# A change to a kernel

A Trainium2 kernel in Tile for eight cores. Each change is traced through the code before it is run; then its result is given, and at the end why.

## The reference

~~~python
import jax, jax.numpy as jnp
from jax import lax
import numpy as np
D_MODEL = 1024
BATCH = 1
SEQ = 512
DEPTH = 2
GRID_W = 64
NA_WIN_ROWS = 8
NA_WIN_COLS = 16
NA_HEADS = 16
NA_HEAD_DIM = D_MODEL // NA_HEADS
MLA_HEADS = 16
MLA_Q_RANK = 384
MLA_KV_RANK = 256
MLA_NOPE = 64
MLA_ROPE = 32
MLA_V = 64
ROPE_BASE = 10000.0
Q_BLOCK = 128
PLE_DIM = 256
EPS = 1e-6
N_MIXERS = 2
N_A = (DEPTH + 1) // 2
N_B = DEPTH // 2
kernel_name = "hybrid_natten_mla_encoder"
def rmsnorm(x, g):
    xf = x.astype(jnp.float32)
    y = xf * lax.rsqrt(jnp.mean(xf * xf, axis=-1, keepdims=True) + EPS)
    return (y * g.astype(jnp.float32)).astype(x.dtype)
def rope_tables(seq, dim):
    inv = 1.0 / (ROPE_BASE ** (jnp.arange(0, dim, 2, dtype=jnp.float32) / dim))
    ang = jnp.arange(seq, dtype=jnp.float32)[:, None] * inv[None, :]
    return jnp.cos(ang), jnp.sin(ang)
def apply_rope(x, cos, sin):
    x1, x2 = jnp.split(x, 2, axis=-1)
    c = cos[None, :, None, :].astype(x.dtype)
    s = sin[None, :, None, :].astype(x.dtype)
    return jnp.concatenate([x1 * c - x2 * s, x1 * s + x2 * c], axis=-1)
def neighbourhood_attention(q, k, v, rpb):
    B, S, H, dh = q.shape
    rows = S // GRID_W
    kr = min(NA_WIN_ROWS, rows)
    kc = NA_WIN_COLS
    qg = q.reshape(B, rows, GRID_W, H, dh)
    kg = k.reshape(B, rows, GRID_W, H, dh)
    vg = v.reshape(B, rows, GRID_W, H, dh)
    cols = jnp.arange(GRID_W)
    col_start = jnp.clip(cols - kc // 2, 0, GRID_W - kc)
    col_idx = col_start[:, None] + jnp.arange(kc)[None, :]
    col_off = col_idx - cols[:, None] + (NA_WIN_COLS - 1)
    scale = dh ** -0.5
    def row_block(r):
        rs = jnp.clip(r - kr // 2, 0, rows - kr)
        q_r = lax.dynamic_index_in_dim(qg, r, axis=1, keepdims=False)
        k_band = lax.dynamic_slice_in_dim(kg, rs, kr, axis=1)
        v_band = lax.dynamic_slice_in_dim(vg, rs, kr, axis=1)
        k_win = k_band[:, :, col_idx]
        v_win = v_band[:, :, col_idx]
        row_off = rs + jnp.arange(kr) - r + (NA_WIN_ROWS - 1)
        bias = rpb[:, row_off[:, None, None], col_off[None, :, :]]
        bias = bias.transpose(0, 2, 1, 3).astype(jnp.float32)
        s = jnp.einsum('bwhd,biwjhd->bhwij', q_r, k_win).astype(jnp.float32) * scale
        s = (s + bias[None]).reshape(B, H, GRID_W, kr * kc)
        pr = jax.nn.softmax(s, axis=-1).reshape(B, H, GRID_W, kr, kc).astype(v.dtype)
        return jnp.einsum('bhwij,biwjhd->bwhd', pr, v_win)
    o = lax.map(row_block, jnp.arange(rows))
    return o.transpose(1, 0, 2, 3, 4).reshape(B, S, H, dh)
def block_attention(q, k, v):
    B, S, H, dqk = q.shape
    nb = S // Q_BLOCK
    qb = q.reshape(B, nb, Q_BLOCK, H, dqk).transpose(1, 0, 2, 3, 4)
    scale = dqk ** -0.5
    def one(qblk):
        s = jnp.einsum('bqhd,bkhd->bhqk', qblk, k).astype(jnp.float32) * scale
        pr = jax.nn.softmax(s, axis=-1).astype(v.dtype)
        return jnp.einsum('bhqk,bkhd->bqhd', pr, v)
    o = lax.map(one, qb)
    return o.transpose(1, 0, 2, 3, 4).reshape(B, S, H, v.shape[-1])
def mixer_na(xn, w_in, rpb, w_out):
    B, S, _ = xn.shape
    hd = NA_HEADS * NA_HEAD_DIM
    q, k, v, z = jnp.split(xn @ w_in, 4, axis=-1)
    shp = (B, S, NA_HEADS, NA_HEAD_DIM)
    o = neighbourhood_attention(q.reshape(shp), k.reshape(shp), v.reshape(shp), rpb)
    return (o.reshape(B, S, hd) * jax.nn.silu(z)) @ w_out
def mixer_mla(xn, w_in, q_norm, w_qb, kv_norm, w_kvb, w_out):
    B, S, _ = xn.shape
    H = MLA_HEADS
    c_q, c_kv, k_rope, z = jnp.split(
        xn @ w_in, [MLA_Q_RANK, MLA_Q_RANK + MLA_KV_RANK, MLA_Q_RANK + MLA_KV_RANK + MLA_ROPE], axis=-1)
    cos, sin = rope_tables(S, MLA_ROPE)
    q = (rmsnorm(c_q, q_norm) @ w_qb).reshape(B, S, H, MLA_NOPE + MLA_ROPE)
    q_nope, q_pe = jnp.split(q, [MLA_NOPE], axis=-1)
    q_pe = apply_rope(q_pe, cos, sin)
    kv = (rmsnorm(c_kv, kv_norm) @ w_kvb).reshape(B, S, H, MLA_NOPE + MLA_V)
    k_nope, v = jnp.split(kv, [MLA_NOPE], axis=-1)
    k_pe = apply_rope(k_rope[:, :, None, :], cos, sin)
    k = jnp.concatenate([k_nope, jnp.broadcast_to(k_pe, (B, S, H, MLA_ROPE))], axis=-1)
    q = jnp.concatenate([q_nope, q_pe], axis=-1)
    o = block_attention(q, k, v)
    return (o.reshape(B, S, H * MLA_V) * jax.nn.silu(z)) @ w_out
def setup_float32(seed: int = 0) -> dict:
    key = jax.random.key(0)
    ks = jax.random.split(key, 20)
    f32 = jnp.float32
    def w(k, shape, fan_in):
        return jax.random.normal(k, shape, f32) * fan_in ** -0.5
    def gain(k, shape):
        return 1.0 + 0.05 * jax.random.normal(k, shape, f32)
    na_in = 4 * NA_HEADS * NA_HEAD_DIM
    mla_in = MLA_Q_RANK + MLA_KV_RANK + MLA_ROPE + MLA_HEADS * MLA_V
    return {
        "x": jax.random.normal(ks[0], (BATCH, SEQ, D_MODEL), f32),
        "p": jax.random.normal(ks[1], (DEPTH, BATCH, SEQ, PLE_DIM), f32),
        "norm_g": gain(ks[2], (DEPTH, D_MODEL)),
        "na_w_in": w(ks[3], (N_A, D_MODEL, na_in), D_MODEL),
        "na_rpb": 0.1 * jax.random.normal(ks[4], (N_A, NA_HEADS, 2 * NA_WIN_ROWS - 1, 2 * NA_WIN_COLS - 1), f32),
        "na_w_out": w(ks[5], (N_A, NA_HEADS * NA_HEAD_DIM, D_MODEL), NA_HEADS * NA_HEAD_DIM),
        "mla_w_in": w(ks[6], (N_B, D_MODEL, mla_in), D_MODEL),
        "mla_q_norm": gain(ks[7], (N_B, MLA_Q_RANK)),
        "mla_w_qb": w(ks[8], (N_B, MLA_Q_RANK, MLA_HEADS * (MLA_NOPE + MLA_ROPE)), MLA_Q_RANK),
        "mla_kv_norm": gain(ks[9], (N_B, MLA_KV_RANK)),
        "mla_w_kvb": w(ks[10], (N_B, MLA_KV_RANK, MLA_HEADS * (MLA_NOPE + MLA_V)), MLA_KV_RANK),
        "mla_w_out": w(ks[11], (N_B, MLA_HEADS * MLA_V, D_MODEL), MLA_HEADS * MLA_V),
        "ple_norm": gain(ks[12], (DEPTH, D_MODEL)),
        "ple_w_gate": w(ks[13], (DEPTH, D_MODEL, D_MODEL), D_MODEL),
        "ple_w_proj": w(ks[14], (DEPTH, PLE_DIM, D_MODEL), PLE_DIM),
        "final_norm": gain(ks[15], (D_MODEL,)),
    }
def reference_float32(x, p, norm_g, na_w_in, na_rpb, na_w_out, mla_w_in, mla_q_norm, mla_w_qb,
              mla_kv_norm, mla_w_kvb, mla_w_out, ple_norm, ple_w_gate, ple_w_proj, final_norm):
    for i in range(DEPTH):
        xn = rmsnorm(x, norm_g[i])
        j = i // N_MIXERS
        if i % N_MIXERS == 0:
            y = mixer_na(xn, na_w_in[j], na_rpb[j], na_w_out[j])
        else:
            y = mixer_mla(xn, mla_w_in[j], mla_q_norm[j], mla_w_qb[j],
                          mla_kv_norm[j], mla_w_kvb[j], mla_w_out[j])
        h = x + y
        gate = jax.nn.sigmoid(rmsnorm(h, ple_norm[i]) @ ple_w_gate[i])
        x = h + gate * (p[i] @ ple_w_proj[i])
    return rmsnorm(x, final_norm)
_drawn_inputs = setup_float32
def setup_float32(seed=0):
    import zlib
    import numpy as np
    out = dict(_drawn_inputs(seed))
    spreads = {}
    factors = {'norm_g': 6.554, 'na_rpb': 8.0, 'mla_q_norm': 8.0, 'mla_kv_norm': 8.0, 'ple_norm': 99.981}
    for name, (base, spread) in spreads.items():
        noise = np.random.default_rng([zlib.crc32(name.encode()), seed]).standard_normal(out[name].shape)
        drawn = base * np.exp(spread * noise) if base else spread * noise
        out[name] = __import__('jax').numpy.asarray(drawn.astype(out[name].dtype))
    for name, factor in factors.items():
        out[name] = (out[name] * factor).astype(out[name].dtype)
    return out
def setup_inputs():
    return {k: jnp.asarray(v).astype(jnp.bfloat16) for k, v in setup_float32(0).items()}
def reference(**inputs):
    out = reference_float32(**{k: v.astype(jnp.float32) for k, v in inputs.items()})
    return jax.tree.map(lambda v: v.astype(jnp.bfloat16), out)
~~~

## The kernel

This version passes the check below. Parts that the changes do not touch are left out, as marked.

~~~python
import numpy as np
from concourse.replica_groups import get_cc_xor_peer_info
from concourse import mybir
import concourse.bass as bass
BF = mybir.dt.bfloat16
F32 = mybir.dt.float32
F16 = mybir.dt.float16
F32R = mybir.dt.float32r
A = mybir.AluOpType
ACTF = mybir.ActivationFunctionType
AX = mybir.AxisListType
ET = mybir.EngineType
GROUPS = [list(range(8))]
EPS = 1e-6
SC = 96.0 ** -0.5
def input_shard_spec():
    c8 = ("core_a", "core_b", "hbm")
    return {
        "p": (None, None, c8, None),
        "na_rpb": (None, c8, None, None),
        "mla_w_qb": (None, None, c8),
        "mla_w_kvb": (None, None, c8),
    }
ALIAS = {
    "xall": "xT", "wo1": "wr", "wg1": "xw",
    "h1": "h0", "hp1": "hp", "th1": "gs", "t3": "t1", "x2": "hpg",
    "sz1": "zs", "z1t": "zth", "ph1": "rB", "ob": "th", "hg1": "hg",
    "q1_0": "qz0", "q1_1": "qz1", "k1_0": "kTp", "k1_1": "zf", "v1": "vTp", "go": "gz",
    "oall": "wcl", "kraw0": "dlo", "kraw1": "dhi", "D": "BM", "pj1": "wk4",
}
def _tables():
    import ml_dtypes
    bf = ml_dtypes.bfloat16
    ident = np.eye(128, dtype=np.float32)
    rev = ident[::-1].copy()
    mask = np.zeros((128, 3, 32), np.float32)
    for ti, b in enumerate((0, 1, 3)):
        for pr in range(128):
            col = 16 * b + 15 - pr % 16
            st = min(max(col - 8, 0), 48)
            for cc in range(32):
                kc = 16 * b - 8 + cc
                if not (st <= kc < st + 16):
                    mask[pr, ti, cc] = -1e9
    pos = np.arange(512, dtype=np.float32)
    inv = (1.0 / (10000.0 ** (np.arange(0, 32, 2, dtype=np.float32) / 32))).astype(np.float32)
    ang = pos[:, None] * inv[None, :]
    c, s = np.cos(ang).T, np.sin(ang).T
    cs = np.concatenate([c, c, -s, s], 0)
    cs = (np.concatenate([cs, cs], 0) / 16).astype(np.float16)
    bfc = np.concatenate([ident, rev, mask.reshape(128, 96)], 1).astype(bf)
    c32 = np.concatenate([c, c], 0)
    s32 = np.concatenate([-s, s], 0)
    csk = np.stack([np.tile(c32, (4, 1)), np.tile(s32, (4, 1))], 1).astype(np.float32)
    return bfc, cs, csk
def kernel(tc, ins, outs):
# ... lines 57 to 61 left out
    out = outs[0]
    sync, act, dve, pool, pe = nc.sync, nc.scalar, nc.vector, nc.gpsimd, nc.tensor
    def after(inst, dep):
        tc.add_manual_dep(inst.ins, dep.ins.name,
                          mybir.DependencyInfo(mybir.DependencyClass.Sync, mybir.DependencyReason.DATA), reason="gate")
    with tc.sbuf_pool(name="sb", bufs=1) as P, tc.psum_pool(name="ps", bufs=1) as PS, \
            tc.manual_schedule(engines={ET.PE, ET.DVE, ET.Activation, ET.Pool, ET.SP}):
        def T(shape, dt, name, bufs=1):
            return P.tile(shape, dt, name=name, tag=ALIAS.get(name, name), bufs=bufs)
        def ptile(tag, bufs):
            return lambda shape, name, dt=F32: PS.tile(shape, dt, name=name, tag=tag, bufs=bufs)
        mmps, tpps, sps, smps = ptile("mm", 2), ptile("tp", 2), ptile("s", 2), ptile("sm", 2)
        wz = T([128, 512], BF, "warm")
        dve.memset(wz[:], 0.0)
        one1 = T([1, 1], F32, "one1")
        dve.memset(one1[:], 1.0)
        rpT = T([128, 2, 249], BF, "rpT")
        dve.memset(rpT[:], 0.0)
        epst = T([128, 1], F32, "epst")
        dve.memset(epst[:], EPS)
        dum = T([1, 1], F32, "dum")
        mh = T([128, 1], F32, "mh")
        dve.memset(mh[:], -0.5)
        def table(func):
            act.activation(dum[:], one1[:], func)
        table(ACTF.Sqrt)
        def warm(n, ps=None, cols=512):
            if ps is None:
                ps = smps([128, 512], "fill")
            for _ in range(n):
                pe.matmul(ps[:, 0:cols], lhsT=wz[:, 0:128], rhs=wz[:, 0:cols], start=True, stop=True)
        x = ins["x"][0]
        bfc = T([128, 352], BF, "bfc")
        xw = T([128, 8192], BF, "xw")
        xt = [xw[:, 1024 * t:1024 * t + 1024] for t in range(4)]
        wb = [xw[:, 4096 + 1024 * j:5120 + 1024 * j].rearrange("p (k n) -> p k n", k=8) for j in range(4)]
        grow = T([37, 128], BF, "grow")
        sync.dma_start(out=xt[0], in_=x[0:128, :])
        sync.dma_start(out=bfc[:], in_=bfc_d[:, :])
        sync.dma_start(out=grow[0:16, :], in_=ins["norm_g"].rearrange("i (k p) -> (i k) p", p=128))
        for t in range(1, 4):
            sync.dma_start(out=xt[t], in_=x[128 * t:128 * t + 128, :])
        pid = sync.partition_id()
        w_in = ins["na_w_in"][0].rearrange("(k p) n -> p k n", p=128)
        rpb = ins["na_rpb"]
        def window(h, a, n, b, m, lo, hi):
            sync.dma_start(out=rpT[16 * a + b:16 * (a + n - 1) + b + m, h, lo:hi],
                           in_=bass.AP(rpb, 465 * h - 8 + 31 * a + b + lo, [[31, n], [1, m], [1, hi - lo]]))
        for j in range(4):
            for s in range(2):
                sync.dma_start(out=wb[j][:, 4 * s:4 * s + 4, :],
                               in_=w_in[:, 4 * s:4 * s + 4, bass.ds(pid * 128 + 1024 * j, 128)])
            if j == 1:
                window(0, 1, 7, 0, 16, 0, 249)
                window(1, 0, 7, 0, 16, 0, 249)
                window(0, 0, 1, 0, 8, 8, 249)
                window(0, 0, 1, 8, 8, 0, 249)
                window(1, 7, 1, 0, 8, 0, 249)
                window(1, 7, 1, 8, 8, 0, 241)
        xo = T([64, 1024], BF, "xo")
        sync.dma_start(out=xo[:], in_=x[bass.ds(pid * 64, 64), :])
        po = T([64, 2, 256], BF, "po")
        sync.dma_start(out=po[:], in_=ins["p"][:, 0].rearrange("i t c -> t i c"))
        sync.dma_start(out=grow[16:32, :], in_=ins["ple_norm"].rearrange("i (k p) -> (i k) p", p=128))
        sync.dma_start(out=grow[32:35, :], in_=ins["mla_q_norm"][0].rearrange("(k p) -> k p", p=128))
        sync.dma_start(out=grow[35:37, :], in_=ins["mla_kv_norm"][0].rearrange("(k p) -> k p", p=128))
        def loadw(src, kt, n, name, split, gate=None):
            t = T([128, kt, n], BF, name)
            v = src.rearrange("(k p) n -> p k n", p=128)
            st = kt // split
            for s in range(split):
                i = sync.dma_start(out=t[:, s * st:(s + 1) * st, :], in_=v[:, s * st:(s + 1) * st, :])
                if gate is not None and s == 0:
                    after(i, gate)
            return t
        w1v = ins["mla_w_in"][0].rearrange("(k p) n -> p k n", p=128)
        pj0 = loadw(ins["ple_w_proj"][0], 2, 1024, "pj0", 2)
        wkr = T([128, 8, 32], BF, "wkr")
        sync.dma_start(out=wkr[:], in_=w1v[:, :, 640:672])
        wo0 = loadw(ins["na_w_out"][0], 8, 1024, "wo0", 8)
        wg0 = T([128, 8, 1024], BF, "wg0")
        wg0v = ins["ple_w_gate"][0].rearrange("(k p) n -> p k n", p=128)
        NG = 4
        for s in range(NG):
            sync.dma_start(out=wg0[:, s, :], in_=wg0v[:, s, :])
        idb, rev = bfc[:, 0:128], bfc[:, 128:256]
        maskc = bfc[:, 256:352].rearrange("p (t c) -> p t c", t=3)
        warm(5)
        gps = smps([128, 16], "gps", BF)
        pe.transpose(gps[:], grow[0:16, :], idb[0:16, 0:16])
        gT0 = T([128, 16], F32, "gT0")
        dve.tensor_copy(gT0[:], gps[:])
        zf = T([128, 640], F32, "zf")
        qz = [T([128, 512], F32R, f"qz{h}") for h in range(2)]
# ... lines 156 to 158 left out
        ones16 = T([128, 128], F16, "ones16")
        idf = T([128, 128], F32, "idf")
        onesf = T([128, 128], F32, "onesf")
        onesr = T([128, 128], F32R, "onesr")
        pool.memset(zf[:], 0.0)
        pool.memset(ones16[:], 1.0)
        pool.memset(onesf[:], 1.0)
        pool.tensor_copy(qz[0][64:128, :], zf[64:128, 0:512])
        pool.tensor_copy(qz[1][0:64, :], zf[0:64, 0:512])
        pool.tensor_copy(kTp[:].rearrange("p a b -> p (a b)"), zf[:])
        pool.memset(vTp[:], 0.0)
        pool.tensor_copy(onesr[:], onesf[:])
        pool.tensor_copy(id16[:], idb)
        pool.tensor_copy(idf[:], idb)
        ss = T([128, 4], F32, "ss")
        xT = T([128, 8, 512], F32R, "xT")
        wra = T([128, 4, 8, 128], F32R, "wr")
        wr = [wra[:, j] for j in range(4)]
        qp = mmps([128, 512], "qp")
        for t in range(4):
            jk = T([128, 1024], BF, "junk", bufs=2)
            act.activation(jk[:], xt[t], ACTF.Square, accum_out=ss[:, t:t + 1])
            tp = tpps([128, 8, 128], f"xtp{t}", BF)
            for k in range(8):
                pe.transpose(tp[:, k, :], xt[t][:, 128 * k:128 * k + 128], idb)
            if t in (1, 2):
                warm(2, qp)
            for lo, hi in (((0, 4), (4, 8)) if t == 0 else ((0, 8),)):
                dve.tensor_tensor(xT[:, lo:hi, 128 * t:128 * t + 128], tp[:, lo:hi],
                                  gT0[:, lo:hi].unsqueeze(2).broadcast_to([128, hi - lo, 128]), A.mult)
        rt = T([128, 4], F32, "rt")
        act.activation(rt[:], ss[:], ACTF.Sqrt, scale=1.0 / 1024, bias=epst[:])
        table(ACTF.Exp)
        rstd = T([128, 4], F32, "rstd")
        dve.reciprocal(rstd[:], rt[:])
        rhi = T([128, 4], F32R, "rhi")
        rlo = T([128, 4], F32, "rlo")
        dve.tensor_copy(rhi[:], rstd[:])
        dve.tensor_tensor(rlo[:], rstd[:], rhi[:], A.subtract)
        dhi = T([128, 4, 128], F32R, "dhi")
        dlo = T([128, 4, 128], F32R, "dlo")
        BM = T([128, 3, 2, 2, 8, 16], BF, "BM")
        for j in (0, 1):
            for k4 in range(4):
                pool.tensor_copy(wr[j][:, 2 * k4:2 * k4 + 2, :], wb[j][:, 2 * k4:2 * k4 + 2, :])
        CL = 0.125
        NP = ((0, 64), (64, 0))
        rB = T([128, 512], F32, "rB")
        r3d = rB[:].rearrange("p (r c) -> p r c", r=8)
        gT = T([128, 37], F32, "gT")
        gTc = T([128, 5], F32, "gTc")
        xoT = T([128, 8, 64], F16, "xoT")
        pT = T([128, 2, 2, 64], BF, "pT")
        pleB0 = T([128, 8, 64], F16, "pleB0")
        g1B = T([128, 8, 64], F16, "g1B")
        pleB1 = T([128, 8, 64], F16, "pleB1")
        wk4 = T([128, 8, 2, 128], BF, "wk4")
        pair = T([128, 64], F32, "pair")
        csx = T([128, 2, 512], F16, "csx")
        selz = T([128, 2, 128], F32, "selz")
        selb = T([128, 2, 128], F32R, "selb")
        vt = T([128, 5, 128], F16, "vt")
        zs = T([128, 512], F32, "zs")
        zth = T([128, 512], F32, "zth")
        sz = T([128, 512], F32, "sz")
        gz = T([128, 512], F16, "gz")
        o0 = T([128, 8, 64], F16, "o0")
        ccA = tc.collective(replica_groups=GROUPS, shared_outs=[o0[:]], sems=1)
        cA = ccA.__enter__()
        N = {n: [None] * 4 for n in ("S", "nm", "Pm", "rs", "ri", "di", "tp", "PT", "OT")}
        X = {}
        def proj(ps, j, ks=range(8), lo=0, hi=512):
            for k in ks:
                pe.matmul(ps[:, lo:hi], lhsT=wr[j][:, k, :], rhs=xT[:, k, lo:hi], start=(k == 0), stop=(k == 7))
        proj(qp, 0, lo=0, hi=256)
        proj(qp, 0, lo=256, hi=512)
        kp = mmps([128, 512], "kp")
        def n_dhi():
            dve.tensor_tensor(dhi[:], idf[:].unsqueeze(1).broadcast_to([128, 4, 128]),
                              rhi[:].unsqueeze(2).broadcast_to([128, 4, 128]), A.mult)
            for t in range(2):
                act.mul(dlo[:, t, :], idf[:], rlo[:, t:t + 1])
            dve.tensor_tensor(dlo[:, 2:4], idf[:].unsqueeze(1).broadcast_to([128, 2, 128]),
                              rlo[:, 2:4].unsqueeze(2).broadcast_to([128, 2, 128]), A.mult)
        def n_ka():
            proj(kp, 1, range(5, 8))
        def n_kb():
            proj(kp, 1, range(0, 5))
        def n_rBmm():
            X["rBp"] = smps([128, 512], "rBp")
            for e, d in enumerate((dhi, dlo)):
                pe.matmul(X["rBp"][:], lhsT=onesr[:], rhs=d[:].rearrange("p t c -> p (t c)"), start=(e == 0), stop=(e == 1))
        def n_rB():
            act.copy(rB[:], X["rBp"][:])
        def n_qz(h):
            sl = slice(64 * h, 64 * h + 64)
            dve.tensor_tensor(qz[h][sl].rearrange("p (b r c) -> p b r c", b=4, r=8),
                              qp[sl, :].rearrange("p (r b c) -> p b r c", r=8, b=4),
                              rB[sl, :].rearrange("p (r b c) -> p b r c", r=8, b=4), A.mult)
        def n_kT():
            dve.scalar_tensor_tensor(kTp[:, :, 8:72], kp[:].rearrange("p (r c) -> p r c", r=8), 0.125, r3d, A.mult, A.mult)
        def castw(j, i, eng):
            if eng == "ACT":
                act.copy(wr[j][:, 4 * i:4 * i + 4, :], wb[j][:, 4 * i:4 * i + 4, :])
            else:
                for k in (2 * i, 2 * i + 1):
                    pool.tensor_copy(wr[j][:, 2 * k:2 * k + 2, :], wb[j][:, 2 * k:2 * k + 2, :])
        def n_w2(i):
            castw(2, i, "ACT")
        def n_w3(i):
            castw(3, i, "ACT")
        def n_gp():
            X["gp"] = smps([128, 37], "gps2", BF)
            pe.transpose(X["gp"][:], grow[:], idb[0:37, 0:37])
        def n_gT():
            dve.tensor_copy(gT[:], X["gp"][:])
        def n_gTc():
            dve.tensor_scalar(gTc[:], gT[:, 32:37], CL, None, A.mult)
        def n_xo():
            X["xo"] = tpps([128, 8, 64], "xop", BF)
            for k in range(8):
                pe.transpose(X["xo"][:, k, :], xo[:, 128 * k:128 * k + 128], idb[0:64, 0:64])
        def n_xoT():
            act.copy(xoT[:], X["xo"][:])
        def n_pt():
            X["pt"] = tpps([128, 2, 2, 64], "ptp", BF)
            for i in range(2):
                for k in range(2):
                    pe.transpose(X["pt"][:, i, k, :], po[:, i, 128 * k:128 * k + 128], idb[0:64, 0:64])
        def n_pT():
            dve.tensor_scalar(pT[:], X["pt"][:], 0.5, None, A.mult)
        def n_B(th):
            ty, h = divmod(th, 10)
            base = rpT[:, h, :]
            for hf in range(2):
                tv = bass.AP(base.tensor, base.offset + 16 * hf, [list(base.ap[0]), [31, 8], [1, 16]])
                pool.tensor_tensor(BM[:, ty, h, hf], tv,
                                   maskc[:, ty, 16 * hf:16 * hf + 16].unsqueeze(1).broadcast_to([128, 8, 16]), A.add)
        def gain(t, c0):
            pool.tensor_copy(t[:], gT[:, c0:c0 + 8].unsqueeze(2).broadcast_to([128, 8, 64]))
        def n_pb0():
            gain(pleB0, 16)
        def n_g1B():
            gain(g1B, 8)
        def n_pb1():
            gain(pleB1, 24)
        def rope_cols(o, n, sc):
            wk4v = wk4[:].rearrange("p k m (e c) -> p k m e c", e=4)
            pool.tensor_copy(wk4v[:, :, o // 128, :, o % 128:o % 128 + n],
                             wkr[:, :, sc:sc + n].unsqueeze(2).broadcast_to([128, 8, 4, n]))
        def n_wk4a():
            rope_cols(0, 32, 0)
        def n_wk4b():
            rope_cols(128, 16, 16)
        def n_wk4c():
            rope_cols(144, 16, 0)
        def n_pair():
            pool.tensor_tensor(pair[:], idf[:, 0:64], idf[:, 64:128], A.add)
        def n_csx():
            pool.memset(csx[0:64, 0, :], 1.0 / 16)
            pool.memset(csx[64:128, 1, :], 1.0 / 16)
        def n_sel():
            pool.memset(selz[:], 0.0)
            for h in range(2):
                n0, p0 = NP[h]
                pool.memset(selz[0:64, h, n0:n0 + 64], 1.0)
                pool.memset(selz[64:128, h, p0:p0 + 64], 1.0)
            pool.tensor_copy(selb[:], selz[:])
        def n_S(b):
            S = N["S"][b] = (sps if b < 2 else smps)([128, 2, 256], f"S{b}")
            for h in range(2):
                pe.matmul(S[:, h, :], lhsT=rev, rhs=BM[:, (0, 1, 1, 2)[b], h].rearrange("p a b c -> p (a b c)"), start=True, stop=False)
                pe.matmul(S[:, h, :], lhsT=qz[h][:, 128 * b:128 * b + 128],
                          rhs=kTp[:, :, 16 * b:16 * b + 32].rearrange("p r (f c) -> p f r c", f=2), start=False, stop=True)
        def n_m(b):
            N["nm"][b] = T([128, 2], F32, "nm", bufs=4)
            dve.tensor_reduce(N["nm"][b][:], N["S"][b][:], AX.X, A.max, negate=True)
        def n_e(b):
            N["Pm"][b] = T([128, 2, 256], F16, "Pm", bufs=3)
            N["rs"][b] = T([128, 2], F32, "rs", bufs=4)
            for h in range(2):
                act.activation(N["Pm"][b][:, h, :], N["S"][b][:, h, :], ACTF.Exp, bias=N["nm"][b][:, h:h + 1], scale=1.0,
                               accum_out=N["rs"][b][:, h:h + 1])
        def n_r(b):
            N["ri"][b] = T([128, 2], F32, "ri", bufs=4)
            dve.reciprocal(N["ri"][b][:], N["rs"][b][:])
        def n_d(b):
            N["di"][b] = T([128, 2, 128], F16, "di", bufs=3)
            (dve if b in (0, 1) else pool).tensor_tensor(
                N["di"][b][:], id16[:].unsqueeze(1).broadcast_to([128, 2, 128]),
                N["ri"][b][:].unsqueeze(2).broadcast_to([128, 2, 128]), A.mult)
        def n_t(b):
            tp = N["tp"][b] = tpps([128, 2, 2, 128], f"ptp{b}")
            for h in range(2):
                for hf in range(2):
                    pe.matmul(tp[:, h, hf, :], lhsT=N["Pm"][b][:, h, 128 * hf:128 * hf + 128], rhs=N["di"][b][:, h, :],
                              start=True, stop=True)
        def n_P(b):
            N["PT"][b] = T([128, 2, 2, 128], F16, "PT", bufs=3)
            if b in (2,):
                dve.tensor_copy(N["PT"][b][:], N["tp"][b][:])
            else:
                act.copy(N["PT"][b][:], N["tp"][b][:])
        def n_O(b):
            OT = N["OT"][b] = (mmps if b < 2 else sps)([128, 128], f"OT{b}")
            for hf in range(2):
                for h in range(2):
                    pe.matmul(OT[64 * h:64 * h + 64, :], lhsT=vt[:, b + hf, 64 * h:64 * h + 64],
                              rhs=N["PT"][b][:, h, hf, :], start=(hf == 0), stop=(hf == 1))
        def n_g(b):
            X["g"] = dve.scalar_tensor_tensor(gz[:].rearrange("p (r c) -> p r c", r=8)[:, :, 16 * b:16 * b + 16],
                                              N["OT"][b][:].rearrange("p (r c) -> p r c", r=8), 0.5,
                                              sz[:].rearrange("p (r c) -> p r c", r=8)[:, :, 16 * b:16 * b + 16], A.mult, A.mult)
        def n_va():
            X["vp"] = mmps([128, 512], "vp")
            proj(X["vp"], 2, range(0, 4))
        def n_vb():
            proj(X["vp"], 2, range(4, 8))
        def n_vT():
            v3d = X["vp"][:].rearrange("p (r c) -> p r c", r=8)
            dve.tensor_tensor(vTp[:, 1:4], v3d[:, :, 8:56].rearrange("p r (t c) -> p t r c", t=3),
                              r3d[:, :, 8:56].rearrange("p r (t c) -> p t r c", t=3), A.mult)
            dve.tensor_tensor(vTp[:, 0, :, 8:16], v3d[:, :, 0:8], r3d[:, :, 0:8], A.mult)
            dve.tensor_tensor(vTp[:, 4, :, 0:8], v3d[:, :, 56:64], r3d[:, :, 56:64], A.mult)
        def n_vtp():
            X["vtp"] = tpps([128, 5, 128], "vtp", F16)
            for t in range(5):
                pe.transpose(X["vtp"][:, t, :], vTp[:, t].rearrange("p r c -> p (r c)"), id16[:])
        def n_vt():
            dve.tensor_copy(vt[:], X["vtp"][:])
        def n_za():
            X["zp"] = mmps([128, 512], "zp")
            proj(X["zp"], 3, range(0, 4))
        def n_zb():
            proj(X["zp"], 3, range(4, 8))
        def n_zs():
            dve.tensor_tensor(zs[:], X["zp"][:], rB[:], A.mult)
        def n_zth():
            act.activation(zth[:], zs[:], ACTF.Tanh, scale=0.5)
        def n_sz():
            dve.scalar_tensor_tensor(sz[:], zth[:], 1.0, zs[:], A.add, A.mult)
        def n_w():
            warm(2)
        NE = {n[2:]: f for n, f in locals().items() if n[:2] == "n_"}
        for step in (
            "B00 dhi B01 rBmm kb rB B11 w20 qz1 pair w21 B10 ka qz0 w30 B21 "
            "va w31 kT B20 S0 csx xo m0 gp S2 xoT gT pt e0 S1 m2 "
            "pb1 vb pb0 m1 e2 wk4a r0 pT S3 d0 e1 gTc vT t0 sel za "
            "P0 r2 m3 g1B vtp r1 e3 d2 d1 zb vt wk4c r3 d3 t1 zs "
            "t2 P1 wk4b P2 zth O1 t3 sz O0 P3 O2 g0 O3 g1 g2 w "
            "g3 "
        ).split():
            if step in NE:
                NE[step]()
            else:
                n = next(n for n in (step[:-1], step[:-2]) if n in NE)
                NE[n](int(step[len(n):]))
        g_last = X["g"]
        pp0 = smps([128, 8, 64], "pp0")
        for n in range(8):
            for k in range(2):
                pe.matmul(pp0[:, n, :], lhsT=pj0[:, k, 128 * n:128 * n + 128], rhs=pT[:, 0, k, :], start=(k == 0), stop=(k == 1))
        table(ACTF.Sqrt)
        ph0 = T([128, 8, 64], F16, "ph0")
        act.copy(ph0[:], pp0[:])
        inc = cA.remote_dma_broadcast_einops(o0[:], gz[:].rearrange("p (s f) -> p s f", s=8), remote_sem=cA.sems[0],
                                             rearrange="R p S f -> S p R f")
# ... lines 426 to 428 left out
        kall = T([128, 8, 3, 64], F16, "kall")
        rall = T([128, 8, 4], F32, "rall")
        xall = T([128, 8, 8, 64], F16, "xall")
        ccB = tc.collective(replica_groups=GROUPS, shared_outs=[call[:], kall[:], rall[:], xall[:]], sems=4)
        cB = ccB.__enter__()
        for s in range(NG, 8):
            i = sync.dma_start(out=wg0[:, s, :], in_=wg0v[:, s, :])
            if s == NG:
                after(i, g_last)
        wcl = T([128, 8, 640], BF, "wcl")
        for s in range(4):
            sync.dma_start(out=wcl[:, 2 * s:2 * s + 2, :], in_=w1v[:, 2 * s:2 * s + 2, 0:640])
        csk = T([128, 2, 64], F32, "csk")
        sync.dma_start(out=csk[:], in_=csk_d[:, :, bass.ds(pid * 64, 64)])
        wqb = T([128, 3, 192], BF, "wqb")
        sync.dma_start(out=wqb[:], in_=ins["mla_w_qb"][0].rearrange("(k p) n -> p k n", p=128))
        wkvb = T([128, 2, 256], BF, "wkvb")
        sync.dma_start(out=wkvb[:], in_=ins["mla_w_kvb"][0].rearrange("(k p) n -> p k n", p=128))
        for h in range(2):
            sl = slice(64 - 64 * h, 128 - 64 * h)
            sync.dma_start(out=csx[sl, h, :], in_=cs_d[sl, :])
        wzh = T([128, 8, 128], BF, "wzh")
        ph0g = T([128, 8, 64], F16, "ph0g")
        pool.tensor_tensor(ph0g[:], ph0[:], g1B[:], A.mult)
        H2 = ((0, 4), (4, 8))
        def matT(w, act_t, name):
            res = []
            for a, (lo, hi) in enumerate(H2):
                ps = mmps([128, 4, 64], f"{name}{a}")
                for m in range(lo, hi):
                    for k in range(8):
                        pe.matmul(ps[:, m - lo, :], lhsT=w[:, k, 128 * m:128 * m + 128], rhs=act_t[:, k, :],
                                  start=(k == 0), stop=(k == 7))
                res.append(ps)
            return res
        yps = matT(wo0, o0, "yp")
        h0 = T([128, 8, 64], F32, "h0")
        hg = T([128, 8, 64], F16, "hg")
        sq = T([128, 8, 64], F16, "sq", bufs=2)
        for a, (lo, hi) in enumerate(H2):
            dve.tensor_tensor(h0[:, lo:hi], yps[a][:], xoT[:, lo:hi], A.add)
            dve.tensor_tensor(hg[:, lo:hi], h0[:, lo:hi], pleB0[:, lo:hi], A.mult)
            act.activation(sq[:, lo:hi], h0[:, lo:hi], ACTF.Square, scale=1.0 / 32)
        hp = T([128, 8, 64], F16, "hp")
        pool.tensor_tensor(hp[:], h0[:], ph0[:], A.add)
        hpg = T([128, 8, 64], F16, "hpg")
        pool.tensor_tensor(hpg[:], hp[:], g1B[:], A.mult)
        gps_ = [mmps([128, 4, 64], f"gp{a}") for a in range(2)]
        def gate0(a, ks):
            for m in range(4 * a, 4 * a + 4):
                for k in ks:
                    pe.matmul(gps_[a][:, m - 4 * a, :], lhsT=wg0[:, k, 128 * m:128 * m + 128], rhs=hg[:, k, :],
                              start=(k == 0 and m == 4 * a), stop=(k == 7), skip_group_check=True)
        gate0(0, range(0, 4))
        gate0(1, range(0, 4))
        s0 = smps([128, 64], "s0")
        for m in range(8):
            pe.matmul(s0[:], lhsT=ones16[:], rhs=sq[:, m, :], start=(m == 0), stop=(m == 7))
        gate0(0, range(4, 8))
        gate0(1, range(4, 8))
        rt0 = T([128, 64], F32, "rt0")
        act.activation(rt0[:], s0[:], ACTF.Sqrt, bias=epst[:])
        table(ACTF.Exp)
        r0 = T([128, 64], F32, "r0")
        dve.reciprocal(r0[:], rt0[:])
        gs = T([128, 8, 64], F32, "gs")
        th = T([128, 8, 64], F16, "th")
        t1 = T([128, 8, 64], F16, "t1")
        x1g = T([128, 8, 64], F16, "x1g")
        for a, (lo, hi) in enumerate(H2):
            dve.tensor_tensor(gs[:, lo:hi], gps_[a][:], r0[:].unsqueeze(1).broadcast_to([128, 4, 64]), A.mult)
            act.activation(th[:, lo:hi], gs[:, lo:hi], ACTF.Tanh, scale=0.5)
        table(ACTF.Sqrt)
        for a, (lo, hi) in enumerate(H2):
            dve.tensor_tensor(t1[:, lo:hi], th[:, lo:hi], ph0g[:, lo:hi], A.mult)
            dve.tensor_tensor(x1g[:, lo:hi], t1[:, lo:hi], hpg[:, lo:hi], A.add)
        t2 = T([128, 8, 64], F16, "t2")
        dve.tensor_tensor(t2[:], th[:], ph0[:], A.mult)
        x1 = T([128, 8, 64], F16, "x1")
        dve.tensor_tensor(x1[:], t2[:], hp[:], A.add)
        cpq = mmps([128, 3, 64], "cpq")
        cpk = mmps([128, 2, 64], "cpk")
        kr = smps([128, 2, 64], "kr")
        warm(7, cpq[:].rearrange("p m t -> p (m t)"), 192)
        def latent(ks, start):
            for ps, w, n in ((kr, [wk4[:, :, m, :] for m in range(2)], 2),
                             (cpk, [wcl[:, :, 128 * m:128 * m + 128] for m in (3, 4)], 2),
                             (cpq, [wcl[:, :, 128 * m:128 * m + 128] for m in range(3)], 3)):
                for m in range(n):
                    for k in ks:
                        pe.matmul(ps[:, m, :], lhsT=w[m][:, k, :], rhs=x1g[:, k, :], start=(k == 0 and m == 0), stop=(k == 7),
                                  skip_group_check=True)
# ... lines 521 to 535 left out
        def slab(name, key, j, s, e, gate=None):
            if key not in W1:
                W1[key] = T([128, 2 if key == "pj1" else 8, 1024], BF, key)
            i = sync.dma_start(out=W1[key][:, s:e, :],
                               in_=ins[name][j].rearrange("(k p) n -> p k n", p=128)[:, s:e, :])
            if gate is not None:
                after(i, gate)
# ... lines 543 to 556 left out
        for c, (src, lo, n) in enumerate(((sq1, 0, 8), (csq, 0, 3), (csq, 3, 2))):
# ... lines 558 to 574 left out
        QS = 1.0 / 16
# ... lines 576 to 607 left out
        def wts2():
            for k in range(4, 8):
                slab("ple_w_gate", "wg1", 1, k, k + 1, W1["go"] if k == 4 else None)
# ... lines 611 to 616 left out
        D = T([128, 8, 64], F32R, "D")
# ... lines 618 to 626 left out
        RND = [(0, 0), (0, 1), (1, 0), (1, 1), (0, 2), (1, 2), (0, 3), (1, 3)]
        M = {n: [None] * 8 for n in ("S", "mx", "nb", "Pm", "rs", "ri", "di", "tp", "PT")}
        def e_D(_):
            dve.tensor_tensor(D[:], pair[:].unsqueeze(1).broadcast_to([128, 8, 64]), rall[:, :, 2:3].broadcast_to([128, 8, 64]), A.mult)
        def e_psc(_):
            for e in range(2):
                pool.tensor_copy(psc[64 * e:64 * e + 64], rall[64 * e:64 * e + 64, e::2, :])
        def e_x1n(_):
            W1["xn"] = dve.tensor_tensor(x1n[:], x1g[:], r1B[:].unsqueeze(1).broadcast_to([128, 8, 64]), A.mult)
        def e_xall(_):
            inc2 = cB.remote_dma_broadcast_einops(xall[:].rearrange("p r k t -> p r (k t)"), x1n[:].rearrange("p k t -> p (k t)"),
                                                  remote_sem=cB.sems[2], repeat="R p f -> S p R f")
            cB.wait_inc(cB.sems[2], inc2, acquire=[xall[:]])
            ccB.__exit__(None, None, None)
            W1["ccC"] = tc.collective(replica_groups=GROUPS, shared_outs=[o1r[:]], sems=1)
            W1["cC"] = W1["ccC"].__enter__()
            wts1()
        def e_kr(h):
            n0 = NP[h][0]
            act.copy(kraw[h][n0:n0 + 64, :], kps[n0:n0 + 64, :])
        def e_rp(h):
            p0 = NP[h][1]
            pool.tensor_copy(kraw[h][p0:p0 + 64, :].rearrange("p (r t) -> p r t", r=8), kall[p0:p0 + 64, :, 2, :])
        def e_qmm(h):
            for k in range(3):
                pe.matmul(qps[h][:], lhsT=wq1[:, k, h, :], rhs=call[:, :, k, :], start=(k == 0), stop=(k == 2))
        def e_rk(h):
            pe.matmul(rk[h][:], lhsT=selb[:, h, :], rhs=D[:].rearrange("p r t -> p (r t)"), start=True, stop=True)
        def e_q(h):
            dve.tensor_tensor(q1[h][:], qps[h][:], csx[:, h, :], A.mult)
        def e_k(h):
            dve.tensor_tensor(k1[h][:], kraw[h][:], rk[h][:], A.mult)
        def e_vmm(t):
            for k in range(2):
                for e in range(2):
                    pe.matmul(v1p[64 * e:64 * e + 64, t, :].rearrange("p (h d) -> p h d", h=2), lhsT=kall[:, 2 * t + e, k, :],
                              rhs=wkv[:, k, :, 64:128], start=(k == 0), stop=(k == 1))
        def e_v(t):
            act.mul(v1[:, t, :], v1p[:, t, :], psc[:, t, 3:4])
        def e_S(R):
            h, b = RND[R]
            S = M["S"][R] = (sps if R % 2 else smps)([128, 512], f"T{R}")
            pe.matmul(S[:], lhsT=q1[h][:, 128 * b:128 * b + 128], rhs=k1[h][:], start=True, stop=True)
        def e_m(R):
            M["mx"][R] = T([128, 1], F32, "mx1", bufs=4)
            dve.tensor_reduce(M["mx"][R][:], M["S"][R][:], AX.X, A.max)
        def e_n(R):
            M["nb"][R] = T([128, 1], F32, "nb1", bufs=4)
            dve.tensor_scalar(M["nb"][R][:], M["mx"][R][:], psc[:, RND[R][1], 1:2], None, A.mult)
        def e_e(R):
            M["Pm"][R] = T([128, 512], F16, "Pm1", bufs=4)
            M["rs"][R] = T([128, 1], F32, "rs1", bufs=4)
            act.activation(M["Pm"][R][:], M["S"][R][:], ACTF.Exp, bias=M["nb"][R][:], scale=psc[:, RND[R][1], 0:1],
                           accum_out=M["rs"][R][:])
        def e_r(R):
            M["ri"][R] = T([128, 1], F32, "ri1", bufs=4)
            dve.reciprocal(M["ri"][R][:], M["rs"][R][:])
        def e_d(R):
            M["di"][R] = T([128, 128], F16, "di1", bufs=4)
            (dve if R in (7,) else pool).tensor_scalar(M["di"][R][:], id16[:], M["ri"][R][:], None, A.mult)
        def e_t(R):
            tp = M["tp"][R] = tpps([128, 4, 128], f"qtp{R}")
            for kk in range(4):
                pe.matmul(tp[:, kk, :], lhsT=M["Pm"][R][:, 128 * kk:128 * kk + 128], rhs=M["di"][R][:], start=True, stop=True)
        def e_P(R):
            M["PT"][R] = T([128, 4, 128], F16, "PT1", bufs=4)
            if R in (0, 3, 4, 6):
                dve.tensor_copy(M["PT"][R][:], M["tp"][R][:])
            else:
                act.copy(M["PT"][R][:], M["tp"][R][:])
        def e_O(R):
            h, b = RND[R]
            if "a" not in W1:
                W1["a"] = mmps([128, 256], "O1a")
            if b > 1 and "b" not in W1:
                W1["b"] = sps([128, 256], "O1b")
            for kk in range(4):
                pe.matmul(W1["ab"[b // 2]][64 * h:64 * h + 64, 128 * (b % 2):128 * (b % 2) + 128],
                          lhsT=v1[:, kk, 64 * h:64 * h + 64], rhs=M["PT"][R][:, kk, :], start=(kk == 0), stop=(kk == 3))
        def z_ps():
            if "z" not in W1:
                W1["z"] = mmps([128, 512], "z1p")
            return W1["z"]
        def e_w(_):
            warm(2, z_ps())
        def e_z(k):
            pe.matmul(z_ps()[:], lhsT=wzh[:, k, :], rhs=xall[:, :, k, :], start=(k == 0), stop=(k == 7))
        def e_zt(_):
            act.activation(z1t[:], z_ps()[:], ACTF.Tanh, scale=0.5)
        def e_sz(_):
            dve.scalar_tensor_tensor(sz1[:], z1t[:], 1.0, z_ps()[:], A.add, A.mult)
        def e_go(e):
            W1["go"] = dve.scalar_tensor_tensor(go[:, 256 * e:256 * e + 256], W1["ab"[e]][:], 0.5, sz1[:, 256 * e:256 * e + 256], A.mult, A.mult)
        EMIT = {n[2:]: f for n, f in locals().items() if n[:2] == "e_"}
# ... lines 721 to 748 left out
        oall = [oallt[:, e] for e in range(2)]
# ... lines 750 to 756 left out
        for a, (lo, hi) in enumerate(H2):
# ... lines 758 to 761 left out
        g1 = [mmps([128, 256], f"g1p{e}") for e in range(2)]
        def gate1(e, ks):
            for k in ks:
                for hf in range(2):
                    pe.matmul(g1[e][64 * hf:64 * hf + 64, :], lhsT=hg1[:, k, :],
                              rhs=W1["wg1"][:, k, 512 * hf + 256 * e:512 * hf + 256 * e + 256], start=(k == 0), stop=(k == 7))
# ... lines 768 to 785 left out
        t3 = T([128, 512], F16, "t3")
# ... lines 787 to 806 left out
        r3 = T([128, 1], F32, "r3")
# ... lines 808 to 812 left out
        for arm in tc.SwitchCoreId([mybir.EngineType.Pool, mybir.EngineType.SP, mybir.EngineType.Activation], n=512):
# ... lines 814 to 824 left out
            for e in range(2):
                sl = slice(256 * e, 256 * e + 256)
                cD.wait_inc(cD.sems[e], got, acquire=[oall[e]])
                sync.dma_start(out=ov[0][:, 1:8, sl], in_=oall[e][0:64, 1:8])
                act.dma_start(out=ov[1][:, 1:8, sl], in_=oall[e][64:128, 1:8])
        ccD.__exit__(None, None, None)
~~~

## The check

Each version is built for the chip and then run in the instruction-level simulator with its race detector on. The run must end, and the outputs must be finite and agree with the reference within bounds. A version can fail by a data race, a semaphore race, a deadlock, NaN or inf, wrong values, a read of memory that it has not written, or a refusal by the build. The simulator fills memory that was never written with NaN and refuses most reads of bytes that still belong to an earlier tile. Tile gives a tile its slot at its first write; tiles of one tag take their slots in the order in which the code first writes them, while other ready work may be reordered; a deadlock over slots is found when the kernel is built.

## Change 1, to the kernel above

~~~diff
--- before.py
+++ after.py
@@ -22,11 +22,11 @@
         "mla_w_kvb": (None, None, c8),
     }
 ALIAS = {
-    "xall": "xT", "wo1": "wr", "wg1": "xw",
+    "xall": "xT", "wg1": "xw",
     "h1": "h0", "hp1": "hp", "th1": "gs", "t3": "t1", "x2": "hpg",
     "sz1": "zs", "z1t": "zth", "ph1": "rB", "ob": "th", "hg1": "hg",
     "q1_0": "qz0", "q1_1": "qz1", "k1_0": "kTp", "k1_1": "zf", "v1": "vTp", "go": "gz",
-    "oall": "wcl", "kraw0": "dlo", "kraw1": "dhi", "D": "BM", "pj1": "wk4",
+    "oall": "wcl", "kraw1": "dhi", "D": "BM", "pj1": "wk4",
 }
 def _tables():
     import ml_dtypes
@@ -75,7 +75,7 @@
         dve.memset(wz[:], 0.0)
         one1 = T([1, 1], F32, "one1")
         dve.memset(one1[:], 1.0)
-        rpT = T([128, 2, 249], BF, "rpT")
+        rpT = T([128, 2, 256], BF, "rpT")
         dve.memset(rpT[:], 0.0)
         epst = T([128, 1], F32, "epst")
         dve.memset(epst[:], EPS)
@@ -84,7 +84,7 @@
         dve.memset(mh[:], -0.5)
         def table(func):
             act.activation(dum[:], one1[:], func)
-        table(ACTF.Sqrt)
+        table(ACTF.Exp)
         def warm(n, ps=None, cols=512):
             if ps is None:
                 ps = smps([128, 512], "fill")
@@ -104,20 +104,20 @@
         pid = sync.partition_id()
         w_in = ins["na_w_in"][0].rearrange("(k p) n -> p k n", p=128)
         rpb = ins["na_rpb"]
-        def window(h, a, n, b, m, lo, hi):
-            sync.dma_start(out=rpT[16 * a + b:16 * (a + n - 1) + b + m, h, lo:hi],
+        def window(h, a, n, b, m, lo, hi, eng=sync):
+            eng.dma_start(out=rpT[16 * a + b:16 * (a + n - 1) + b + m, h, lo:hi],
                            in_=bass.AP(rpb, 465 * h - 8 + 31 * a + b + lo, [[31, n], [1, m], [1, hi - lo]]))
+        window(0, 0, 1, 0, 8, 8, 249, act)
+        window(0, 0, 1, 8, 8, 0, 249, act)
+        window(1, 7, 1, 0, 8, 0, 249, act)
+        window(1, 7, 1, 8, 8, 0, 241, act)
         for j in range(4):
             for s in range(2):
                 sync.dma_start(out=wb[j][:, 4 * s:4 * s + 4, :],
                                in_=w_in[:, 4 * s:4 * s + 4, bass.ds(pid * 128 + 1024 * j, 128)])
             if j == 1:
-                window(0, 1, 7, 0, 16, 0, 249)
-                window(1, 0, 7, 0, 16, 0, 249)
-                window(0, 0, 1, 0, 8, 8, 249)
-                window(0, 0, 1, 8, 8, 0, 249)
-                window(1, 7, 1, 0, 8, 0, 249)
-                window(1, 7, 1, 8, 8, 0, 241)
+                window(0, 1, 7, 0, 16, 0, 256)
+                window(1, 0, 7, 0, 16, 0, 256)
         xo = T([64, 1024], BF, "xo")
         sync.dma_start(out=xo[:], in_=x[bass.ds(pid * 64, 64), :])
         po = T([64, 2, 256], BF, "po")
@@ -137,7 +137,6 @@
         w1v = ins["mla_w_in"][0].rearrange("(k p) n -> p k n", p=128)
         pj0 = loadw(ins["ple_w_proj"][0], 2, 1024, "pj0", 2)
         wkr = T([128, 8, 32], BF, "wkr")
-        sync.dma_start(out=wkr[:], in_=w1v[:, :, 640:672])
         wo0 = loadw(ins["na_w_out"][0], 8, 1024, "wo0", 8)
         wg0 = T([128, 8, 1024], BF, "wg0")
         wg0v = ins["ple_w_gate"][0].rearrange("(k p) n -> p k n", p=128)
@@ -171,36 +170,47 @@
         pool.tensor_copy(id16[:], idb)
         pool.tensor_copy(idf[:], idb)
         ss = T([128, 4], F32, "ss")
-        xT = T([128, 8, 512], F32R, "xT")
-        wra = T([128, 4, 8, 128], F32R, "wr")
-        wr = [wra[:, j] for j in range(4)]
+        xT = T([128, 8, 512], F16, "xT")
         qp = mmps([128, 512], "qp")
+        kp = mmps([128, 512], "kp")
+        def proj(ps, j, ks=range(8), lo=0, hi=512):
+            for k in ks:
+                pe.matmul(ps[:, lo:hi], lhsT=wb[j][:, k, :], rhs=xT[:, k, lo:hi], start=(k == 0), stop=(k == 7))
+        ve0 = T([128, 4], F32, "ve0")
+        rstd = T([128, 4], F32, "rstd")
+        dhi = T([128, 4, 128], F32R, "dhi")
+        def diag(lo, hi):
+            pool.tensor_scalar(ve0[:, lo:hi], ss[:, lo:hi], 1.0 / 1024, EPS, A.mult, A.add)
+            pool.tensor_tensor(rstd[:, lo:hi], ve0[:, lo:hi], mh[:].broadcast_to([128, hi - lo]), A.pow)
+            pool.tensor_tensor(dhi[:, lo:hi], idf[:].unsqueeze(1).broadcast_to([128, hi - lo, 128]),
+                               rstd[:, lo:hi].unsqueeze(2).broadcast_to([128, hi - lo, 128]), A.mult)
         for t in range(4):
             jk = T([128, 1024], BF, "junk", bufs=2)
             act.activation(jk[:], xt[t], ACTF.Square, accum_out=ss[:, t:t + 1])
-            tp = tpps([128, 8, 128], f"xtp{t}", BF)
-            for k in range(8):
-                pe.transpose(tp[:, k, :], xt[t][:, 128 * k:128 * k + 128], idb)
-            if t in (1, 2):
+            cols = slice(128 * t, 128 * t + 128)
+            if t < 3:
+                tp = tpps([128, 8, 128], f"xtp{t}", BF)
+                parts = [(tp, 0, 8)]
+            else:
+                parts = [(tpps([128, 8, 128], "xtp3", BF), 0, 4), (smps([128, 8, 128], "xtp4", BF), 4, 8)]
+            for tp, a, b in parts:
+                for k in range(a, b):
+                    pe.transpose(tp[:, k, :], xt[t][:, 128 * k:128 * k + 128], idb)
+            if t == 1:
                 warm(2, qp)
-            for lo, hi in (((0, 4), (4, 8)) if t == 0 else ((0, 8),)):
-                dve.tensor_tensor(xT[:, lo:hi, 128 * t:128 * t + 128], tp[:, lo:hi],
+            if t == 2:
+                proj(qp, 0, lo=0, hi=256)
+                proj(kp, 1, lo=0, hi=256)
+                diag(0, 3)
+            if t == 3:
+                proj(qp, 0, lo=256, hi=384)
+                for k in range(4, 8):
+                    act.mul(xT[:, k, cols], parts[1][0][:, k, :], gT0[:, k:k + 1])
+                diag(3, 4)
+            for lo, hi in (((0, 4), (4, 8)) if t == 0 else ((0, parts[0][2]),)):
+                dve.tensor_tensor(xT[:, lo:hi, cols], parts[0][0][:, lo:hi],
                                   gT0[:, lo:hi].unsqueeze(2).broadcast_to([128, hi - lo, 128]), A.mult)
-        rt = T([128, 4], F32, "rt")
-        act.activation(rt[:], ss[:], ACTF.Sqrt, scale=1.0 / 1024, bias=epst[:])
-        table(ACTF.Exp)
-        rstd = T([128, 4], F32, "rstd")
-        dve.reciprocal(rstd[:], rt[:])
-        rhi = T([128, 4], F32R, "rhi")
-        rlo = T([128, 4], F32, "rlo")
-        dve.tensor_copy(rhi[:], rstd[:])
-        dve.tensor_tensor(rlo[:], rstd[:], rhi[:], A.subtract)
-        dhi = T([128, 4, 128], F32R, "dhi")
-        dlo = T([128, 4, 128], F32R, "dlo")
         BM = T([128, 3, 2, 2, 8, 16], BF, "BM")
-        for j in (0, 1):
-            for k4 in range(4):
-                pool.tensor_copy(wr[j][:, 2 * k4:2 * k4 + 2, :], wb[j][:, 2 * k4:2 * k4 + 2, :])
         CL = 0.125
         NP = ((0, 64), (64, 0))
         rB = T([128, 512], F32, "rB")
@@ -227,29 +237,11 @@
         cA = ccA.__enter__()
         N = {n: [None] * 4 for n in ("S", "nm", "Pm", "rs", "ri", "di", "tp", "PT", "OT")}
         X = {}
-        def proj(ps, j, ks=range(8), lo=0, hi=512):
-            for k in ks:
-                pe.matmul(ps[:, lo:hi], lhsT=wr[j][:, k, :], rhs=xT[:, k, lo:hi], start=(k == 0), stop=(k == 7))
-        proj(qp, 0, lo=0, hi=256)
-        proj(qp, 0, lo=256, hi=512)
-        kp = mmps([128, 512], "kp")
-        def n_dhi():
-            dve.tensor_tensor(dhi[:], idf[:].unsqueeze(1).broadcast_to([128, 4, 128]),
-                              rhi[:].unsqueeze(2).broadcast_to([128, 4, 128]), A.mult)
-            for t in range(2):
-                act.mul(dlo[:, t, :], idf[:], rlo[:, t:t + 1])
-            dve.tensor_tensor(dlo[:, 2:4], idf[:].unsqueeze(1).broadcast_to([128, 2, 128]),
-                              rlo[:, 2:4].unsqueeze(2).broadcast_to([128, 2, 128]), A.mult)
-        def n_ka():
-            proj(kp, 1, range(5, 8))
-        def n_kb():
-            proj(kp, 1, range(0, 5))
-        def n_rBmm():
-            X["rBp"] = smps([128, 512], "rBp")
-            for e, d in enumerate((dhi, dlo)):
-                pe.matmul(X["rBp"][:], lhsT=onesr[:], rhs=d[:].rearrange("p t c -> p (t c)"), start=(e == 0), stop=(e == 1))
-        def n_rB():
-            act.copy(rB[:], X["rBp"][:])
+        X["rBp"] = smps([128, 512], "rBp")
+        pe.matmul(X["rBp"][:], lhsT=onesr[:], rhs=dhi[:].rearrange("p t c -> p (t c)"), start=True, stop=True)
+        proj(qp, 0, lo=384, hi=512)
+        proj(kp, 1, lo=256, hi=512)
+        act.copy(rB[:], X["rBp"][:])
         def n_qz(h):
             sl = slice(64 * h, 64 * h + 64)
             dve.tensor_tensor(qz[h][sl].rearrange("p (b r c) -> p b r c", b=4, r=8),
@@ -257,16 +249,6 @@
                               rB[sl, :].rearrange("p (r b c) -> p b r c", r=8, b=4), A.mult)
         def n_kT():
             dve.scalar_tensor_tensor(kTp[:, :, 8:72], kp[:].rearrange("p (r c) -> p r c", r=8), 0.125, r3d, A.mult, A.mult)
-        def castw(j, i, eng):
-            if eng == "ACT":
-                act.copy(wr[j][:, 4 * i:4 * i + 4, :], wb[j][:, 4 * i:4 * i + 4, :])
-            else:
-                for k in (2 * i, 2 * i + 1):
-                    pool.tensor_copy(wr[j][:, 2 * k:2 * k + 2, :], wb[j][:, 2 * k:2 * k + 2, :])
-        def n_w2(i):
-            castw(2, i, "ACT")
-        def n_w3(i):
-            castw(3, i, "ACT")
         def n_gp():
             X["gp"] = smps([128, 37], "gps2", BF)
             pe.transpose(X["gp"][:], grow[:], idb[0:37, 0:37])
@@ -401,11 +383,11 @@
             warm(2)
         NE = {n[2:]: f for n, f in locals().items() if n[:2] == "n_"}
         for step in (
-            "B00 dhi B01 rBmm kb rB B11 w20 qz1 pair w21 B10 ka qz0 w30 B21 "
-            "va w31 kT B20 S0 csx xo m0 gp S2 xoT gT pt e0 S1 m2 "
-            "pb1 vb pb0 m1 e2 wk4a r0 pT S3 d0 e1 gTc vT t0 sel za "
-            "P0 r2 m3 g1B vtp r1 e3 d2 d1 zb vt wk4c r3 d3 t1 zs "
-            "t2 P1 wk4b P2 zth O1 t3 sz O0 P3 O2 g0 O3 g1 g2 w "
+            "B00 B01 B11 qz1 pair B10 qz0 B21 "
+            "va kT B20 S0 csx xo m0 gp S2 xoT gT pt e0 S1 m2 "
+            "pb1 vb pb0 m1 e2 r0 pT S3 d0 e1 gTc vT t0 sel za "
+            "P0 r2 m3 g1B vtp r1 e3 d2 d1 zb vt r3 d3 t1 zs "
+            "t2 P1 P2 zth O1 t3 sz O0 P3 O2 g0 O3 g1 g2 w "
             "g3 "
         ).split():
             if step in NE:
@@ -435,6 +417,9 @@
             i = sync.dma_start(out=wg0[:, s, :], in_=wg0v[:, s, :])
             if s == NG:
                 after(i, g_last)
+        sync.dma_start(out=wkr[:], in_=w1v[:, :, 640:672])
+        for f in "abc":
+            NE["wk4" + f]()
         wcl = T([128, 8, 640], BF, "wcl")
         for s in range(4):
             sync.dma_start(out=wcl[:, 2 * s:2 * s + 2, :], in_=w1v[:, 2 * s:2 * s + 2, 0:640])
~~~

### Trace

1. The diff in order:
 - ALIAS: `wo1` and `kraw0` get tags of their own; `wr` and `dlo` disappear.
 - `rpT` grows from 249 to 256 columns. The first table is Exp.
 - Four edge `window` calls move to the ACT queue, before the `wb` loads; the two large ones use `0, 256`.
 - The `wkr` DMA moves behind the `wg0` tail, and the three `wk4` copies move with it.
 - `xT` becomes F16, and `proj` takes `wb` (BF) directly. `kp` is named before the loop.
 - `diag` on Pool replaces the `rt/rstd/rhi/rlo/dhi/dlo` chain.
 - Tile t=3 is split between tags `tp` and `sm`; the projections are interleaved with the transposes.
 - `rBp` takes one matmul. Steps `dhi rBmm rB ka kb w2x w3x wk4x` leave the list.

2. Windows: are bounds and coverage right? Each core holds 2 heads × 465 = 930 elements. `window(0,1,7,0,16,0,256)` starts at -8+31 = 23 and ends at 23+186+15+255 = 479. `window(1,0,7,...)` runs from 457 to 457+186+15+255 = 913. The ACT ones start at 0, 0, 674 and 682, the last two ending at 674+7+248 = 929 and 682+7+240 = 929. All lie inside 0..929. Destinations are head 0 partitions 16–127 and head 1 partitions 0–111 on SP, then head 0 0–15 and head 1 112–127 on ACT: disjoint. `n_B` reads up to 16+217+15 = 248, so the seven new columns are unused, and its partition step comes from `base.ap[0]`. The corners not loaded still hold the zeros of `dve.memset(rpT[:], 0.0)`, as before. Tile derives the memset-to-DMA and DMA-to-Pool waits on both queues. Bounds and order close here.

3. Table: `Square` is used while Exp's set is active. The Trainium skill says the back end places a load before any activation that needs one, so the dummy call concerns time only. The later `table(ACTF.Sqrt)` stays before `rt0`.

4. Are BF weights against an F16 moving operand legal? `matT` already multiplies BF `wo0` by F16 `o0`, with an F32 PSUM result, so that operand pair is in use on TensorE. The range of `x*g` is some tens, far under F16's maximum. `wr` was only an F32R copy of `wb`, so no weight value changes. `wb` lives in `xw`, whose next tile is `wg1`; the last reads are now the `zb` matmuls. The printed `wg1` slabs 4–7 wait on `W1["go"]`; wts1 is partly left out, but a first write to `wg1` must wait for the slot's release by those matmuls, which depend on nothing of `wg1`.

5. Loop, t=0: Square writes `ss[:,0]`, eight transposes fill `xtp0`, and DVE writes `xT` in two halves. t=1: `warm(2, qp)` makes the first write of `qp`. t=2: `proj(qp, 0, lo=0, hi=256)` and the same for `kp` read columns 0–255, written at t=0 and t=1. `diag(0, 3)` reads `ss` columns 0–2, column 2 written by the Square just above. DVE then writes columns 256–383. t=3: `proj(qp, 0, lo=256, hi=384)` reads exactly those. ACT writes k 4–7 of columns 384–511 and DVE k 0–3, since `parts[0][2]` is 4. `diag(3, 4)` reads column 3. After the loop come `qp` 384–511 and `kp` 256–511. Every column is written before it is read, and each piece covers k 0–7.

6. Do the several `start=True` groups in `qp` erase each other? The Trainium skill's PSUM page says `first_mm` clears bits over the bank, not data, and an open group would be hurt. Groups 0–255, 256–383 and 384–511 each run k=0..7 to the end before the next begins in that bank, and `kp` is a different bank. Nothing accumulates into a finished range. `qz` reads `qp` only after all of them, and Tile puts the wait there. The partial sums are intact.

7. Slots in `sm`, two of them: `fill`, `gps`, `xtp4`, `rBp`, `gps2`, then `S2`. `xtp4` takes `fill`'s slot, freed by PE's own matmuls. `rBp` waits for the `gT0` copy, early on DVE. `gps2` waits for the four `act.mul` reads of `xtp4`, which precede it. In `tp`, `xtp2` waits on DVE's t=0 product and `xtp3` on t=1. In `mm`: `qp`, `kp`, `vp`, `zp`; `vp` waits for `qz1` and `qz0`, both listed before `va`, and `zp` for `kT`, listed before `za`. The two `qz` steps need `rB`, whose matmul stands ahead of `va` on PE. No cycle.

8. `diag` operands: `ve0 = ss/1024 + EPS`, then `mh[:].broadcast_to(...)` as exponent -0.5, memset by DVE at the top. All operands are SBUF, which Pool may reach. Pool already produces F32R through `pool.tensor_copy(selb[:], selz[:])`. The Trainium skill does not say whether Pool has `pow`; `mh` has no printed use in the old code, so its users stand in omitted lines, and a power of -0.5 is its evident purpose. Successive Pool instructions stay on the same partitions, so the cross-core warning of the GPSIMD page does not bite; Tile adds dependency waits anyway. `idf` and `onesr` are written earlier on Pool.

9. Precision: is dropping `dlo` harmful? `rB` becomes the F32R rounding of `rstd`, one relative error per token. `qz` is already F32R, so the size is comparable with existing rounding. With gains near 6.5, logits of order 40 to 150 shift by perhaps hundredths if F32R keeps a dozen bits; `xT` in F16 adds random errors of 2^-11 at most per element, averaged over 1024 terms. The gate with gain 100 amplifies h, but a large argument saturates. The bounds are not printed, so a small risk remains open.

10. `rBp` with `start=True, stop=True` sums one nonzero diagonal entry per column, so every partition receives that token's rstd. `act.copy(rB[:], ...)` follows in program order, ahead of `qz` and `kT`; `r3d` views the same tile.

11. Moved `wkr`: SP waits at the `wg0` tail for `g_last`, then loads `wkr`; Pool's three copies wait on it. Everything that `g_last` needs from Pool (`d2`, `d3`, `B` steps, `sel`) is earlier in Pool's order, so no cycle forms. `wk4` columns 0–127, 128–143 and 144–159 with four repeats come from the same `rope_cols` arguments as before, and `latent` reads them later. NE still contains `wk4a`, `wk4b`, `wk4c`. Every remaining step name resolves: `B00` through `B`, `r2` through `r`, `d0` through `d`. No printed line names a removed tile.

12. Space: `wr` (16384 B) goes while `wo1` (8×1024×2 = 16384 B) gains a tag. `dlo` (2048 B) goes while `kraw0` gains one; its dtype is not printed, but 512 columns take at most 2048 B in F32. `xT` shrinks from 16384 to 8192, equal to `xall`'s 8192. `rpT` grows 28 B. The total falls. `kraw[0]` is fully written by `e_kr(0)` on 0–63 and `e_rp(0)` on 64–127.

13. Weighing: no fault was found in order, slots, bounds or legality of printed lines. The riskiest new access is the split read and write of `xT` at t=3, closed by `proj(qp, 0, lo=384, hi=512)` standing after both writers. What remains is the Pool `pow` and the single-rounded rstd against unseen bounds. The forecast is a pass.

Verdict before the run: it passes the check (chance of passing: 83 in 100).

### Result

The version gave wrong values.

~~~text
AssertionError: relative error 2.421156e-02 > 2e-2
assert 0.024211563997344396 < 0.02
~~~

## Trying a fix

The message reports a relative error of 2.421156e-02 where the bound is 2e-2: finite, but too inaccurate. Step 9 left this risk open. The old code split rstd into rhi and the remainder rlo, and two matmuls summed dhi and dlo into rBp. The change writes idf*rstd once into the F32R dhi, so the remainder is lost. One rounding error per token then scales q, k, v and z coherently, and q times k feeds an Exp whose logits the large norm_g gains widen. The F16 xT adds smaller, likely averaging, errors. The repair has to supply the remainder again; doing it beside diag keeps F16 xT, the direct wb operand and the Pool power.

~~~diff
--- before.py
+++ after.py
@@ -211,4 +211,11 @@
                 dve.tensor_tensor(xT[:, lo:hi, cols], parts[0][0][:, lo:hi],
                                   gT0[:, lo:hi].unsqueeze(2).broadcast_to([128, hi - lo, 128]), A.mult)
+        rhi = T([128, 4], F32R, "rhi")
+        rlo = T([128, 4], F32, "rlo")
+        dlo = T([128, 4, 128], F32R, "dlo")
+        dve.tensor_copy(rhi[:], rstd[:])
+        dve.tensor_tensor(rlo[:], rstd[:], rhi[:], A.subtract)
+        pool.tensor_tensor(dlo[:], idf[:].unsqueeze(1).broadcast_to([128, 4, 128]),
+                           rlo[:].unsqueeze(2).broadcast_to([128, 4, 128]), A.mult)
         BM = T([128, 3, 2, 2, 8, 16], BF, "BM")
         CL = 0.125
@@ -239,5 +246,6 @@
         X = {}
         X["rBp"] = smps([128, 512], "rBp")
-        pe.matmul(X["rBp"][:], lhsT=onesr[:], rhs=dhi[:].rearrange("p t c -> p (t c)"), start=True, stop=True)
+        for e, d in enumerate((dhi, dlo)):
+            pe.matmul(X["rBp"][:], lhsT=onesr[:], rhs=d[:].rearrange("p t c -> p (t c)"), start=(e == 0), stop=(e == 1))
         proj(qp, 0, lo=384, hi=512)
         proj(kp, 1, lo=256, hi=512)
~~~

With dhi and dlo summed in one rBp group, rB regains the accuracy of the passing version. The new tiles take 2048 + 32 bytes per partition, while xT gave up 8192. DVE waits for Pool's diag, Pool then for rlo, and PE for dlo; none of these waits runs back, so no cycle forms. The remaining risk is that F16 xT carries most of the excess, which is only about a fifth over the bound. Chance of passing: 66 in 100.

The patched version passed the check.

The run confirms that the restored remainder brings the error within the bound; the patched version was not run on a chip. It does not show how much of the excess each path carried. The patch cures the rounding of the factor. It gives up the single `rBp` matmul and puts two DVE instructions and one Pool product before it, while F16 `xT`, direct `wb` and Pool `diag` stay. The printed lines show no other split that lost its low half.

## Why change 1 failed

Both the kernel before the change and the patched version sum two products in PSUM: `dhi` with the rounded factor and `dlo` with what the rounding left over. That sum protected `rB`, which was then nearly the full fp32 `rstd`.

The rule that decides is that a rounding shared by a token's whole column does not average over the 1024 terms of a projection, nor over the 64 products of a logit. It is reasoned from the code; the runs show that giving the remainder back is enough to meet the bound. How the error divides between the logits and the later gates, with gains near 100, is not run.

A chip that rounds F32R likewise would lose the same accuracy; that is likely, not run.

The trace in hindsight. Step 9 went wrong. It asked whether dropping `dlo` harms and answered "`qz` is already F32R, so the size is comparable with existing rounding". Roundings of `qz` are separate per element and partly cancel over the 64 products of a logit; an error in `rB` is common to a token's column and cannot. The printed old code showed that its author paid for the rest: `dve.tensor_tensor(rlo[:], rstd[:], rhi[:], A.subtract)`, the `dlo` writes and a second matmul. The assumption of "a dozen bits" was unchecked. The step also let saturation dismiss the gain of 100, although arguments near zero do not saturate.

Step 13 then named the t=3 split as the riskiest access and reduced the rounding to a remainder. Its doubt about Pool `pow` is answered by the patched version, which keeps that line and passes.

Step 8 said `mh` has no printed use in the old code; its memset is printed, its readers are not, which is right. The window counts recount correctly, and so do the space counts. Step 11 lists `sel` among what `g_last` needs; in the printed lines `selb` is read only by `e_rk`, so it is not needed there, but the order that the step concludes holds.

To carry over. When a change drops the low half of a hi/lo split and leaves only the high half in a rounded type such as F32R, treat it as a loss of accuracy in a factor shared by a whole column, and follow that common error through the logits and gains instead of comparing it with independent per-element rounding.
